# A change to a kernel

A Trainium2 kernel in Tile for eight cores. Each change is traced through the code before it is run; then its result is given, and at the end why.

## The inputs

From the reference program:

~~~python
D_MODEL = 1024
BATCH = 1
SEQ = 256
DEPTH = 1
RET_HEADS = 8
RET_QK_DIM = 64
RET_V_DIM = 128
RET_CHUNK = 128
ROPE_BASE = 10000.0
MOBA_HEADS = 8
MOBA_HEAD_DIM = 64
MOBA_BLOCK = 256
MOBA_TOPK = 3
MOBA_Q_CHUNK = 32
REL_BUCKETS = 32
REL_MAX_DIST = 2048
PEER_HEADS = 8
PEER_N_KEYS = 128
PEER_N_EXPERTS = PEER_N_KEYS * PEER_N_KEYS
PEER_QUERY_DIM = 256
PEER_TOPK = 16
PEER_TOKEN_CHUNK = 128
NORM_EPS = 1e-6
NEG_INF = -1e30
RET_QK_W = RET_HEADS * RET_QK_DIM
RET_V_W = RET_HEADS * RET_V_DIM
MOBA_W = MOBA_HEADS * MOBA_HEAD_DIM
IN_SIZES = (RET_QK_W, RET_QK_W, RET_V_W, RET_V_W, MOBA_W, MOBA_W, MOBA_W, D_MODEL, D_MODEL)
IN_WIDTH = sum(IN_SIZES)
kernel_name = "hybrid_retention_moba_peer_layer"
_drawn_inputs = setup_float32
def setup_float32(seed: int = 0) -> dict:
    key = jax.random.key(0)
    ks = jax.random.split(key, 14)
    f32 = jnp.float32
    nrm = lambda k, shape, scale: jax.random.normal(k, shape, f32) * scale
    return {
        "x": nrm(ks[0], (BATCH, SEQ, D_MODEL), 1.0),
        "mix_norm_g": 1.0 + nrm(ks[1], (DEPTH, D_MODEL), 0.1),
        "w_in": nrm(ks[2], (DEPTH, D_MODEL, IN_WIDTH), D_MODEL ** -0.5),
        "ret_w_branch": nrm(ks[3], (DEPTH, RET_V_W, D_MODEL), RET_V_W ** -0.5),
        "moba_q_gain": 1.0 + nrm(ks[4], (DEPTH, MOBA_HEAD_DIM), 0.1),
        "moba_k_gain": 1.0 + nrm(ks[5], (DEPTH, MOBA_HEAD_DIM), 0.1),
        "moba_w_branch": nrm(ks[6], (DEPTH, MOBA_W, D_MODEL), MOBA_W ** -0.5),
        "rel_bias": nrm(ks[7], (REL_BUCKETS, MOBA_HEADS), 0.5),
        "w_out": nrm(ks[8], (DEPTH, D_MODEL, D_MODEL), D_MODEL ** -0.5),
        "ffn_norm_g": 1.0 + nrm(ks[9], (DEPTH, D_MODEL), 0.1),
        "peer_w_q": nrm(ks[10], (DEPTH, D_MODEL, PEER_HEADS * PEER_QUERY_DIM), D_MODEL ** -0.5),
        "peer_sub_keys": nrm(ks[11], (DEPTH, PEER_HEADS, 2, PEER_N_KEYS, PEER_QUERY_DIM // 2), (PEER_QUERY_DIM // 2) ** -0.5),
        "peer_u": nrm(ks[12], (DEPTH, PEER_N_EXPERTS, D_MODEL), D_MODEL ** -0.5),
        "peer_v": nrm(ks[13], (DEPTH, PEER_N_EXPERTS, D_MODEL), D_MODEL ** -0.5),
    }
def setup_float32(seed=0):
    import zlib
    import numpy as np
    out = dict(_drawn_inputs(seed))
    spreads = {}
    factors = {'moba_q_gain': 6.11,
     'moba_k_gain': 5.314,
     'ffn_norm_g': 8.0,
     'peer_w_q': 3.923,
     'peer_sub_keys': 3.931,
     'peer_u': 4.33,
     'peer_v': 3.913}
    for name, (base, spread) in spreads.items():
        noise = np.random.default_rng([zlib.crc32(name.encode()), seed]).standard_normal(out[name].shape)
        drawn = base * np.exp(spread * noise) if base else spread * noise
        out[name] = __import__('jax').numpy.asarray(drawn.astype(out[name].dtype))
    for name, factor in factors.items():
        out[name] = (out[name] * factor).astype(out[name].dtype)
    return out
def setup_inputs():
    return {k: jnp.asarray(v).astype(jnp.bfloat16) for k, v in setup_float32(0).items()}
~~~

## The kernel

This version passes the check below.

~~~python
import math
import numpy as np
import ml_dtypes
import concourse.bass as bass
import concourse.tile as tile
from concourse import mybir
DT = mybir.dt
BF, F16, F32, U32, I32 = DT.bfloat16, DT.float16, DT.float32, DT.uint32, DT.int32
AF = mybir.ActivationFunctionType
OP = mybir.AluOpType
AX = mybir.AxisListType
ALL = ("core_a", "core_b", "hbm")
GROUPS = [list(range(8))]
EPS = 1e-6
NEG = -1e30
def input_shard_spec():
    return {
        "ret_w_branch": (None, None, ALL),
        "moba_w_branch": (None, None, ALL),
        "rel_bias": (None, ALL),
        "w_out": (None, None, ALL),
        "peer_w_q": (None, None, ALL),
        "peer_sub_keys": (None, ALL, None, None, None),
        "peer_u": (None, ALL, None),
        "peer_v": (None, ALL, None),
    }
def _tables():
    bf = ml_dtypes.bfloat16
    half = 32
    inv = np.float32(10000.0) ** (-np.arange(half, dtype=np.float32) / np.float32(half))
    ang = np.arange(256, dtype=np.float32)[:, None] * inv[None, :].astype(np.float32)
    c, s = np.cos(ang), np.sin(ang)
    rope = np.stack([np.concatenate([c, c], 1), np.concatenate([-s, s], 1)], 1)
    rope = rope.reshape(2, 128, 2, 64).transpose(1, 0, 2, 3)
    lg = np.log1p(-np.exp2(-5.0 - np.arange(8, dtype=np.float64)))
    rel = np.arange(256)[None, :] - np.arange(256)[:, None]
    dec = np.where(rel >= 0, np.exp(np.maximum(rel, 0)[None] * lg[:, None, None]), 0.0)
    dec = np.concatenate([dec[:, :128, :], dec[:, 128:, 128:]], 2) / 8
    n = np.arange(256)
    nf = np.maximum(n, 1).astype(np.float32)
    large = 16 + (np.log(nf / np.float32(16)) / np.float32(math.log(2048 / 16)) * np.float32(16)).astype(np.int32)
    bucket = np.where(n < 16, n, np.minimum(large, 31))
    oh = np.zeros((33, 384), np.float32)
    for m in range(384):
        if m <= 255:
            oh[bucket[255 - m], m] = 1
        else:
            oh[32, m] = 1
    eye = np.eye(128, dtype=np.float32)
    return dict(
        rope=np.ascontiguousarray(rope.astype(np.float16)),
        dec=dec.astype(np.float16),
        oh=oh.astype(bf),
        eye32=eye,
        eyes=np.stack([eye, eye[::-1]], 1).astype(bf),
        esel=np.concatenate([np.concatenate([np.zeros((128, 128 * c)), eye, np.zeros((128, 896 - 128 * c))], 1) for c in range(8)], 1).astype(bf),
        io16=np.tile(np.arange(128, dtype=np.float32), (128, 1)).astype(np.float16),
        iof=np.tile(np.arange(16, dtype=np.float32), (128, 1)),
    )
def kernel(tc, ins, outs):
    nc = tc.nc
    out = outs[0]
    tab = {k: nc.inline_tensor(v, name="tab_" + k) for k, v in _tables().items()}
    pid = nc.partition_id()
    ET = mybir.EngineType
    with (
        tc.sbuf_pool(name="big", bufs=1) as big,
        tc.sbuf_pool(name="wk", bufs=2) as wk,
        tc.sbuf_pool(name="ub", bufs=4) as ub,
        tc.psum_pool(name="tp", bufs=2) as tp,
        tc.psum_pool(name="mm", bufs=4) as mm,
        tc.psum_pool(name="pa", bufs=2) as pa,
        tc.tile_pool(name="dr", bufs=1, space=bass.MemoryType.DRAM) as dr,
        tc.manual_schedule(engines={ET.PE, ET.DVE, ET.Activation, ET.SP}),
    ):
        v, a, g, pe = nc.vector, nc.scalar, nc.gpsimd, nc.tensor
        def B(name, shape, dtype, tag=None):
            return big.tile(shape, dtype, name=name, tag=tag or name)
        def MM(name, shape=(128, 512), dtype=F32):
            return mm.tile(list(shape), dtype, name=name, tag="mm")
        def TP(name, shape, dtype):
            return tp.tile(list(shape), dtype, name=name, tag="tp")
        wz = B("wz", [128, 128], BF)
        v.memset(wz[:], 0.0)
        def warm(n):
            pwz = pa.tile([128, 512], F32, name="pwz", tag="pa")
            for _ in range(n):
                pe.matmul(pwz[:, 0:128], wz[:], wz[:], start=True, stop=True)
        warm(24)
        wrm = B("wrm", [128, 2], F32)
        v.memset(wrm[:], 0.0)
        a.activation(wrm[:, 1:2], wrm[:, 0:1], AF.Exp)
        x_sb = B("x_sb", [128, 2, 1024], BF)
        xv = ins["x"][0].rearrange("(a p) d -> p a d", p=128)
        eyes = B("eyes", [128, 2, 128], BF)
        oh = B("oh", [33, 384], BF)
        grow = B("grow", [11, 128], BF)
        v.memset(grow[:], 0.0)
        rb = B("rb", [33, 1], BF)
        v.memset(rb[32:33, :], NEG)
        nc.sync.dma_start(x_sb[:, 0, :], xv[:, 0, :])
        a.dma_start(eyes[:], tab["eyes"][:])
        a.dma_start(grow[0:8, :], ins["mix_norm_g"][0].rearrange("(k p) -> k p", p=128))
        nc.sync.dma_start(x_sb[:, 1, :], xv[:, 1, :])
        g.dma_start(rb[0:32, :], ins["rel_bias"][:])
        a.dma_start(oh[:], tab["oh"][:])
        g.dma_start(grow[8:9, :], ins["ffn_norm_g"][:, bass.ds(pid * 128, 128)])
        g.dma_start(grow[9:10, 0:64], ins["moba_q_gain"][:])
        g.dma_start(grow[10:11, 0:64], ins["moba_k_gain"][:])
        w_in = ins["w_in"][0].rearrange("(k p) n -> p k n", p=128)
        w_sb = B("w_sb", [128, 8, 832], BF, "t16")
        segs = [(3072, 64, 0), (3584, 64, 64), (0, 64, 128), (512, 64, 192), (4096, 64, 256),
                (1024, 128, 320), (2048, 128, 448), (4608, 128, 576), (5632, 128, 704)]
        def load_w(lo, hi):
            for src, wd, dst in segs[lo:hi]:
                nc.sync.dma_start(w_sb[:, :, dst:dst + wd], w_in[:, :, bass.ds(pid * wd + src, wd)])
        load_w(0, 2)
        w16 = B("w16", [1, 384], BF)
        wdram = dr.tile([1, 384], BF, name="wdram")
        hank = B("hank", [128, 256], BF)
        eye32 = B("eye32", [128, 128], F32)
        rope = B("rope", [128, 2, 2, 64], F16)
        dec = B("dec", [128, 384], F16)
        xo = B("xo", [128, 2, 128], BF)
        wr = B("wr", [128, 8, 128], BF)
        wm = B("wm", [128, 4, 128], BF)
        keys = B("keys", [128, 2, 128], BF)
        wq = B("wq", [128, 8, 256], BF)
        wo = B("wo", [128, 8, 128], BF)
        iof = B("iof", [128, 16], F32)
        io16 = B("io16", [128, 128], F16)
        iot = B("iot", [128, 128, 16], F16)
        u_in = ins["peer_u"][0].rearrange("(j p) d -> p j d", p=128)
        u_sb = {}
        v_sb = B("v_sb", [128, 16, 1024], BF)
        v_in = ins["peer_v"][0].rearrange("(j p) d -> p j d", p=128)
        gscr = dr.tile([1, 64], F16, name="gscr")
        ngate = [0]
        def gate(ap):
            n = ngate[0]
            ngate[0] += 1
            nc.sync.dma_start(gscr[0:1, 2 * n:2 * n + 2], ap)
        NQ = 1
        u_q = ins["peer_u"][0].rearrange("(c e j) (q x) -> c q j e x", c=8, j=32, q=4)
        def load_u(c):
            ut = ub.tile([128, 2, 1024], BF, name="u_sb")
            if c < NQ:
                for q in range(4):
                    nc.sync.dma_start(ut[q * 32:(q + 1) * 32].rearrange("p t (e x) -> p (t e) x", e=4), u_q[c, q])
            else:
                nc.sync.dma_start(ut[:], u_in[:, 2 * c:2 * c + 2, :])
            u_sb[c] = ut
        ident, anti = eyes[:, 0, :], eyes[:, 1, :]
        id16 = B("id16", [128, 128], F16)
        g.tensor_copy(id16[:], ident)
        ones32 = B("ones32", [128, 128], F32)
        g.memset(ones32[:], 1.0)
        onesb = B("onesb", [128, 1], BF)
        g.memset(onesb[:], 1.0)
        nhalf = B("nhalf", [128, 4], F32)
        g.memset(nhalf[:], -0.5)
        def prsqrt(ap, add):
            v.tensor_scalar(ap, ap, add, None, OP.add)
            g.tensor_tensor(ap, ap, nhalf[:, 0:2], OP.pow)
        ss = B("ss", [128, 2], F32)
        rstd = B("rstd", [128, 2], F32)
        rsh = B("rsh", [128, 2], F32)
        e2 = B("e2", [128, 2], F32)
        def xsq(t):
            junk = wk.tile([128, 1024], BF, name="junk", bufs=1)
            a.activation(junk[:], x_sb[:, t, :], AF.Square, scale=1.0 / 32, accum_out=ss[:, t:t + 1])
        xsq(0)
        xsq(1)
        g.tensor_scalar(rstd[:], ss[:], EPS, None, OP.add)
        g.tensor_tensor(rstd[:], rstd[:], nhalf[:, 0:2], OP.pow)
        xgs = [B("xg%d" % t, [128, 8, 128], F32, "xg%d" % t) for t in range(2)]
        xh = B("xh", [128, 8, 256], F16, "t4a")
        xl = B("xl", [128, 8, 256], F16, "t4b")
        pts = []
        pg = MM("pg", (128, 16), BF)
        gT = B("gT", [128, 16], F32)
        gT2 = B("gT2", [128, 16], F32)
        pe.transpose(pg[:, 0:8], grow[0:8, :], ident[0:8, 0:8])
        v.tensor_copy(gT[:, 0:8], pg[:, 0:8])
        for t in range(2):
            pt = TP("pt", [128, 8, 128], BF)
            for k in range(8):
                pe.transpose(pt[:, k, :], x_sb[:, t, k * 128:(k + 1) * 128], ident)
            pts.append(pt)
        pw = MM("pw")
        pe.matmul(pw[0:1, 0:384], rb[:], oh[:], start=True, stop=True)
        warm(10)
        for t in range(2):
            v.tensor_tensor(xgs[t][:], pts[t][:], gT[:, 0:8, None].to_broadcast([128, 8, 128]), OP.mult)
            a.copy(xh[:, :, t * 128:(t + 1) * 128], xgs[t][:])
        a.copy(w16[:], pw[0:1, 0:384])
        nc.sync.dma_start(eye32[:], tab["eye32"][:])
        load_w(2, 4)
        nc.sync.dma_start(rope[:], tab["rope"][:])
        load_w(4, 6)
        nc.sync.dma_start(wdram[:], w16[:])
        nc.sync.dma_start(dec[:], tab["dec"][bass.ds(pid, 1)].rearrange("a p n -> p (a n)"))
        load_w(6, 7)
        hs_ = wdram[:]
        nc.sync.dma_start(hank[:], bass.AP(tensor=hs_.tensor, offset=hs_.offset, ap=[[1, 128], [1, 256]]))
        load_w(7, 9)
        nc.sync.dma_start(xo[:], xv[:, :, bass.ds(pid * 128, 128)])
        nc.sync.dma_start(wr[:], ins["ret_w_branch"][0].rearrange("(p k) n -> p k n", k=8))
        nc.sync.dma_start(wm[:], ins["moba_w_branch"][0].rearrange("(p k) n -> p k n", k=4))
        nc.sync.dma_start(keys[:], ins["peer_sub_keys"][0, 0].rearrange("c n d -> n c d"))
        v.tensor_tensor(xl[:, :, 0:128], xgs[0][:], xh[:, :, 0:128], OP.subtract)
        v.tensor_scalar(e2[:], ss[:], EPS, EPS, OP.add, OP.mult)
        v.tensor_scalar(rsh[:], rstd[:], 0.5, None, OP.mult)
        v.tensor_tensor(xl[:, :, 128:256], xgs[1][:], xh[:, :, 128:256], OP.subtract)
        ts_ = [slice(t * 128, (t + 1) * 128) for t in range(2)]
        vv = B("vv", [128, 2, 192], F16)
        qkn = B("qkn", [128, 2, 128], F32)
        hq = [B("hq%d" % t, [128, 2], F32) for t in range(2)]
        rqk = B("rqk", [128, 2, 128], F16)
        psA = [MM("psA%d" % t) for t in range(2)]
        psBq = MM("psBq", (128, 2, 128))
        psBv = MM("psBv", (128, 2, 192))
        psBg = pa.tile([128, 2, 128], F32, name="psBg", tag="pa")
        def amm(t, src, start):
            for k in range(8):
                pe.matmul(psA[t][:, 0:128], src[:, k, ts_[t]], w_sb[:, k, 0:128], start=(start and k == 0), stop=(not start and k == 7))
        def bmm(ps, t, lo, hi):
            for k in range(8):
                pe.matmul(ps[:, t, :], xh[:, k, ts_[t]], w_sb[:, k, lo:hi], start=(k == 0), stop=(k == 7))
        diag = B("diag", [128, 2, 128], F32)
        gk = B("gk", [64, 1], F32)
        amm(0, xh, True)
        bmm(psBq, 0, 128, 256)
        a.activation(rqk[:, 0, :], psBq[:, 0, :], AF.Copy, scale=rstd[:, 0:1])
        amm(1, xh, True)
        pg2 = TP("pg2", (128, 16), BF)
        pe.transpose(pg2[:, 0:11], grow[:], ident[0:11, 0:11])
        v.tensor_copy(gT2[:, 0:11], pg2[:, 0:11])
        v.scalar_tensor_tensor(gk[:], gT2[0:64, 9:10], 0.125, gT2[0:64, 10:11], OP.mult, OP.mult)
        amm(0, xl, False)
        bmm(psBq, 1, 128, 256)
        def sqs(t):
            junk2 = wk.tile([128, 2, 64], F32, name="junk2")
            for c in range(2):
                a.activation(junk2[:, c, :], psA[t][:, c * 64:(c + 1) * 64], AF.Square, scale=0.125, accum_out=hq[t][:, c:c + 1])
        def hqp(t):
            v.tensor_scalar(hq[t][:], hq[t][:], e2[:, t:t + 1], None, OP.add)
            g.tensor_tensor(hq[t][:], hq[t][:], nhalf[:, 0:2], OP.pow)
        def qnorm(t):
            v.tensor_tensor(qkn[:, t, :].rearrange("p (c d) -> p c d", c=2),
                            psA[t][:, 0:128].rearrange("p (c d) -> p c d", c=2),
                            hq[t][:, :, None].to_broadcast([128, 2, 64]), OP.mult)
        m1 = B("m1", [128, 2, 2, 64], F32)
        m2 = B("m2", [128, 2, 2, 64], F32)
        rqk16 = B("rqk16", [128, 2, 2, 64], F16)
        def rotary(t, part):
            r3 = rqk[:, t, :].rearrange("p (c d) -> p c d", c=2)
            if part:
                v.tensor_tensor(rqk16[:, t], m1[:, t], m2[:, t], OP.add)
                return
            v.tensor_tensor(m1[:, t], r3, rope[:, t, 0:1, :].to_broadcast([128, 2, 64]), OP.mult)
            for h in range(2):
                o_, i_ = slice(h * 32, h * 32 + 32), slice(32 - h * 32, 64 - h * 32)
                v.tensor_tensor(m2[:, t, :, o_], r3[:, :, i_], rope[:, t, 1:2, o_].to_broadcast([128, 2, 32]), OP.mult)
        rotary(0, 0)
        sqs(0)
        a.activation(rqk[:, 1, :], psBq[:, 1, :], AF.Copy, scale=rstd[:, 1:2])
        amm(1, xl, False)
        rotary(0, 1)
        hqp(0)
        sqs(1)
        qT = B("qT", [64, 256], F32)
        kT = B("kT", [64, 256], F32)
        rT = B("rT", [64, 2, 256], F16)
        prt = TP("prt", [128, 2, 256], F16)
        pq = TP("pqk", [128, 2, 256], F32)
        def qkT(t):
            for c in range(2):
                pe.transpose(pq[0:64, c, ts_[t]], qkn[:, t, c * 64:(c + 1) * 64], eye32[:])
            a.copy(qT[:, ts_[t]], pq[0:64, 0, ts_[t]])
            v.tensor_scalar(kT[:, ts_[t]], pq[0:64, 1, ts_[t]], gk[:], None, OP.mult)
        def rtT(t):
            for c in range(2):
                pe.transpose(prt[0:64, c, ts_[t]], rqk16[:, t, c, :], id16[:])
            a.copy(rT[:, :, ts_[t]], prt[0:64, :, ts_[t]])
        rtT(0)
        bmm(psBv, 0, 256, 448)
        rotary(1, 0)
        hqp(1)
        qnorm(0)
        rotary(1, 1)
        qkT(0)
        rtT(1)
        qnorm(1)
        a.activation(vv[:, 0, :], psBv[:, 0, :], AF.Copy, scale=rstd[:, 0:1])
        qkT(1)
        psr = pa.tile([128, 512], F32, name="psr", tag="pa")
        rs16 = B("rs16", [128, 384], F16)
        pe.matmul(psr[:, 0:256], rT[:, 1, 0:128], rT[:, 0, :], start=True, stop=True)
        pe.matmul(psr[:, 256:384], rT[:, 1, 128:256], rT[:, 0, 128:256], start=True, stop=True)
        psS = [MM("psS%d" % t) for t in range(2)]
        def logits(t):
            n = 128 * (t + 1)
            pe.matmul(psS[t][:, 0:n], qT[:, t * 128:(t + 1) * 128], kT[:, 0:n], start=True, stop=False)
            pe.matmul(psS[t][:, 0:n], anti, hank[:, 256 - n:256], start=False, stop=True)
        nms = [wk.tile([128, 1], F32, name="nm") for _ in range(2)]
        zs = [wk.tile([128, 1], F32, name="z") for _ in range(2)]
        p32s = [wk.tile([128, 256], F32, name="p32") for _ in range(2)]
        p16s = [wk.tile([128, 256], F16, name="p16") for _ in range(2)]
        def smax(t):
            v.tensor_reduce(nms[t][:], psS[t][:, 0:128 * (t + 1)], AX.X, OP.max, negate=True)
        def sexp(t):
            n = 128 * (t + 1)
            a.activation(p32s[t][:, 0:n], psS[t][:, 0:n], AF.Exp, bias=nms[t][:], accum_out=zs[t][:])
        def snorm(t):
            n = 128 * (t + 1)
            v.reciprocal(zs[t][:], zs[t][:])
            v.tensor_scalar(p16s[t][:, 0:n], p32s[t][:, 0:n], zs[t][:], None, OP.mult)
        v.tensor_tensor(rs16[:], psr[:, 0:384], dec[:], OP.mult)
        logits(0)
        smax(0)
        sexp(0)
        logits(1)
        bmm(psBv, 1, 256, 448)
        a.activation(vv[:, 1, :], psBv[:, 1, :], AF.Copy, scale=rstd[:, 1:2])
        smax(1)
        sexp(1)
        snorm(0)
        pso = psr[:, 0:256].rearrange("p (t c) -> p t c", t=2)
        pe.matmul(pso[:, 0, :], rs16[:, 0:128], vv[:, 0, 64:192], start=True, stop=True)
        pe.matmul(pso[:, 1, :], rs16[:, 128:256], vv[:, 0, 64:192], start=True, stop=False)
        pe.matmul(pso[:, 1, :], rs16[:, 256:384], vv[:, 1, 64:192], start=False, stop=True)
        bmm(psBg, 0, 448, 576)
        bmm(psBg, 1, 448, 576)
        psG = [MM("psG%d" % c) for c in range(2)]
        def gates(c):
            for k in range(8):
                pe.matmul(psG[c][:, 0:256], w_sb[:, k, 576 + c * 128:704 + c * 128], xh[:, k, :], start=(k == 0), stop=(k == 7))
        gates(0)
        gates(1)
        mvar = B("mvar", [128, 2, 2], F32)
        for t in range(2):
            st = wk.tile([128, 6], F32, name="st")
            v.bn_stats(st[:], pso[:, t, :])
            v.bn_aggr(mvar[:, t, :], st[:])
        prsqrt(mvar[:, :, 1], EPS)
        snorm(1)
        th = B("th", [128, 2, 128], F32)
        s1 = B("s1", [128, 2, 128], F32)
        for t in range(2):
            a.activation(th[:, t, :], psBg[:, t, :], AF.Tanh, scale=rsh[:, t:t + 1])
        for t in range(2):
            a.activation(diag[:, t, :], eye32[:], AF.Copy, scale=rstd[:, t:t + 1])
        pT = B("pT", [128, 3, 128], F16)
        ptp = TP("ptp", [128, 3, 128], F16)
        for t in range(2):
            for j in range(t + 1):
                pe.transpose(ptp[:, t + j, :], p16s[t][:, j * 128:(j + 1) * 128], id16[:])
        v.tensor_copy(pT[:], ptp[:])
        po = MM("po")
        pe.matmul(po[0:64, 0:128], vv[:, 0, 0:64], pT[:, 0, :], start=True, stop=True)
        pe.matmul(po[0:64, 128:256], vv[:, 0, 0:64], pT[:, 1, :], start=True, stop=False)
        pe.matmul(po[0:64, 128:256], vv[:, 1, 0:64], pT[:, 2, :], start=False, stop=True)
        atT = B("atT", [64, 256], F16)
        a.copy(atT[:], po[0:64, 0:256])
        for t in range(2):
            v.scalar_tensor_tensor(s1[:, t, :], th[:, t, :], 1.0, psBg[:, t, :], OP.add, OP.mult)
        prb = TP("prb", [128, 256], F32)
        for t in range(2):
            pe.matmul(prb[:, t * 128:(t + 1) * 128], ones32[:], diag[:, t, :], start=True, stop=True)
        rbc = B("rbc", [128, 256], F32)
        a.copy(rbc[:], prb[:])
        grT = B("grT", [128, 256], F16)
        pgr = TP("pgr", [128, 2, 128], F16)
        gr = B("gr", [128, 2, 128], F16)
        on = B("on", [128, 2, 128], F32)
        for t in range(2):
            v.scalar_tensor_tensor(on[:, t, :], pso[:, t, :], mvar[:, t, 0:1], s1[:, t, :], OP.subtract, OP.mult)
        for t in range(2):
            v.tensor_scalar(gr[:, t, :], on[:, t, :], mvar[:, t, 1:2], rsh[:, t:t + 1], OP.mult, OP.mult)
            pe.transpose(pgr[:, t, :], gr[:, t, :], id16[:])
        v.tensor_copy(grT[:], pgr[:].rearrange("p a b -> p (a b)"))
        gate(grT[0:1, 0:2])
        nc.sync.dma_start(wq[:], ins["peer_w_q"][0].rearrange("(k p) n -> p k n", p=128))
        nc.sync.dma_start(wo[:], ins["w_out"][0].rearrange("(p k) n -> p k n", k=8))
        nc.sync.dma_start(io16[:], tab["io16"][:])
        nc.sync.dma_start(iof[:], tab["iof"][:])
        warm(20)
        gath_r = B("gath_r", [128, 8, 256], F16, "t4c")
        gath_a = B("gath_a", [128, 4, 256], F16, "t4d")
        with tc.collective(replica_groups=GROUPS, shared_outs=[gath_a[:], gath_r[:]], sems=2, stream="e1") as cc:
            cc.remote_dma_broadcast_einops(gath_a[:], atT[:], remote_sem=cc.sems[0], repeat="R (m k) f -> S (R m) k f", sizes=dict(k=4))
            cc.remote_dma_broadcast_einops(gath_r[:], grT[:], remote_sem=cc.sems[1], repeat="R (m k) f -> S (R m) k f", sizes=dict(k=8))
            cc.wait_inc(cc.sems[0], 16, acquire=[gath_a[:]])
            cc.wait_inc(cc.sems[1], 16, acquire=[gath_r[:]])
        tg = B("tg", [128, 2, 256], F32)
        for c in range(2):
            v.tensor_tensor(tg[:, c, :], psG[c][:, 0:256], rbc[:], OP.mult)
            a.activation(tg[:, c, :], tg[:, c, :], AF.Tanh, scale=0.5)
        xoT = B("xoT", [128, 256], F32)
        xog = B("xog", [128, 256], F32)
        gho = B("gho", [128, 1], F32)
        pxo = TP("pxo", [128, 256], BF)
        for t in range(2):
            pe.transpose(pxo[:, t * 128:(t + 1) * 128], xo[:, t, :], ident)
        a.copy(xoT[:], pxo[:])
        a.activation(xog[:], pxo[:], AF.Copy, scale=gT2[:, 8:9])
        a.activation(wrm[:, 1:2], wrm[:, 0:1], AF.Gelu)
        v.tensor_scalar(gho[:], gT2[:, 8:9], 0.5, None, OP.mult)
        uT = B("uT", [128, 4, 2048], F32)
        uTb = uT[:].bitcast(BF).rearrange("p q (e s) -> p q s e", s=2)
        def utrans(j, eng):
            ptu = TP("ptu", [128, 4, 128], F32)
            for q in range(4):
                pe.transpose(ptu[:, q, :], u_sb[j // 2][:, j % 2, :].bitcast(F32).rearrange("p (m y) -> p y m", y=4)[:, q], eye32[:])
            (v.tensor_copy if eng is v else a.copy)(uT[:, :, j * 128:(j + 1) * 128], ptu[:])
        def utq(j):
            v.transpose(uT[:, :, j * 128:(j + 1) * 128].rearrange("p b (e j) -> p e b j", e=4),
                        u_sb[j // 2][:, j % 2, :].bitcast(F32).rearrange("p (e i b) -> p e b i", e=4, b=4))
        keysT = B("keysT", [128, 2, 128], BF)
        wqT = B("wqT", [128, 2, 1024], BF)
        wqk = B("wqk", [128, 8, 256], F16)
        ptk = TP("ptk", [128, 2, 128], BF)
        for c in range(2):
            pe.transpose(ptk[:, c, :], keys[:, c, :], ident)
        v.tensor_copy(keysT[:], ptk[:])
        psy, psz = MM("psy"), MM("psz")
        for r in range(4):
            pe.matmul(psz[:, 0:256], wm[:, r, :], gath_a[:, r, :], start=(r == 0), stop=(r == 3))
        for r in range(8):
            pe.matmul(psy[:, 0:256], wr[:, r, :], gath_r[:, r, :], start=(r == 0), stop=(r == 7))
        mb_ = B("mb_", [128, 256], F32)
        ma_ = B("ma_", [128, 256], F32)
        m16 = B("m16", [128, 256], F16)
        v.scalar_tensor_tensor(mb_[:], tg[:, 1, :], 1.0, psz[:, 0:256], OP.add, OP.mult)
        v.scalar_tensor_tensor(ma_[:], tg[:, 0, :], 1.0, psy[:, 0:256], OP.add, OP.mult)
        v.tensor_tensor(m16[:], ma_[:], mb_[:], OP.add)
        gath_m = B("gath_m", [128, 8, 256], F16, "t4a")
        with tc.collective(replica_groups=GROUPS, shared_outs=[gath_m[:]], sems=1, stream="e2") as cc:
            cc.remote_dma_broadcast_einops(gath_m[:], m16[:], remote_sem=cc.sems[0], repeat="R (m k) f -> S (R m) k f", sizes=dict(k=8))
            cc.wait_inc(cc.sems[0], 16, acquire=[gath_m[:]])
        gate(m16[0:1, 0:2])
        load_u(0)
        for c in range(2):
            ptq = TP("ptq", [128, 8, 128], BF)
            for k in range(8):
                pe.transpose(ptq[:, k, :], wq[:, k, c * 128:(c + 1) * 128], ident)
            (v.tensor_copy if c else a.copy)(wqT[:, c, :], ptq[:].rearrange("p k d -> p (k d)"))
        warm(12)
        px = MM("px")
        for r in range(8):
            pe.matmul(px[:, 0:256], wo[:, r, :], gath_m[:, r, :], start=(r == 0), stop=(r == 7))
        warm(16)
        x2 = B("x2", [128, 256], F32)
        x2h = B("x2h", [128, 256], F16)
        sq = B("sq", [128, 256], BF)
        pay = B("pay", [128, 256], F16)
        pss_ = B("pss_", [128, 2], F32)
        v.scalar_tensor_tensor(pay[:], px[:, 0:256], gho[:], xog[:], OP.mult, OP.add)
        v.scalar_tensor_tensor(x2[:], px[:, 0:256], 0.5, xoT[:], OP.mult, OP.add)
        a.activation(sq[:], x2[:], AF.Square, scale=1.0 / 32)
        pss2 = MM("pss2", (128, 2))
        for t in range(2):
            pe.matmul(pss2[:, t:t + 1], sq[:, t * 128:(t + 1) * 128], onesb[:], start=True, stop=True)
        v.tensor_scalar(pss_[:], pss2[:], EPS / 8, None, OP.add)
        gx = B("gx", [128, 8, 256], F16, "t4b")
        gxf = gx[:]
        gss = B("gss", [128, 8, 2], F32)
        with tc.collective(replica_groups=GROUPS, shared_outs=[gx[:], gss[:]], sems=2, stream="e2b") as cc:
            cc.remote_dma_broadcast_einops(gx[:], pay[:], remote_sem=cc.sems[0], repeat="R (k x) f -> S (R k) x f", sizes=dict(x=8))
            cc.remote_dma_broadcast_einops(gss[:], pss_[:], remote_sem=cc.sems[1], repeat="R p f -> S p R f")
            cc.wait_inc(cc.sems[0], 16, acquire=[gx[:]])
            cc.wait_inc(cc.sems[1], 16, acquire=[gss[:]])
        for k2 in range(4):
            ps = MM("pwk", (128, 2, 256))
            for kk in range(2):
                for c in range(2):
                    k = k2 * 2 + kk
                    pe.matmul(ps[:, kk, c * 128:(c + 1) * 128], wqT[:, c, :].rearrange("p (m x) -> p x m", x=8)[:, k], keysT[:, c, :],
                              start=True, stop=True)
            a.copy(wqk[:, k2 * 2:k2 * 2 + 2, :], ps[:])
        gate(pss_[0:1, 0:1].bitcast(F16))
        for c in range(1, 8):
            load_u(c)
        esel = B("esel", [128, 1024], BF)
        nc.sync.dma_start(esel[:], tab["esel"][:, bass.ds(pid * 1024, 1024)])
        a.copy(x2h[:], x2[:])
        for j in range(2):
            utq(j)
        warm(14)
        r2 = B("r2", [128, 2], F32)
        v.tensor_reduce(r2[:], gss[:].rearrange("p r t -> p t r"), AX.X, OP.add)
        g.tensor_tensor(r2[:], r2[:], nhalf[:, 0:2], OP.pow)
        psc = [pa.tile([128, 512], F32, name="psc%d" % t, tag="pa") for t in range(2)]
        def scores(t):
            for k in range(8):
                pe.matmul(psc[t][:, 0:256], gxf[:, k, t * 128:(t + 1) * 128], wqk[:, k, :], start=(k == 0), stop=(k == 7))
        scores(0)
        warm(12)
        diag2 = B("diag2", [128, 2, 128], F32, "diag")
        for t in range(2):
            v.tensor_scalar(diag2[:, t, :], eye32[:], r2[:, t:t + 1], None, OP.mult)
        prb2 = TP("prb2", [128, 256], F32)
        for t in range(2):
            pe.matmul(prb2[:, t * 128:(t + 1) * 128], ones32[:], diag2[:, t, :], start=True, stop=True)
        r2bc = B("r2bc", [128, 256], F16)
        a.copy(r2bc[:], prb2[:])
        h2 = B("h2", [128, 8, 256], F16, "t4c")
        scores(1)
        utrans(2, a)
        idxT = [B("idxT%d" % t, [16, 8, 3, 16], F16) for t in range(2)]
        idx = [B("idx%d" % t, [128, 3, 16], F16) for t in range(2)]
        tk = [dict() for _ in range(2)]
        def topk_a(t):
            ps = psc[t]
            top = wk.tile([128, 2, 16], F32, name="top")
            tix = wk.tile([128, 2, 16], U32, name="tix")
            tif = wk.tile([128, 2, 16], F32, name="tif")
            srs = [wk.tile([128, 128], F32, name="sr%d" % c) for c in range(2)]
            sc = [ps[:, c * 128:(c + 1) * 128] for c in range(2)]
            for c in range(2):
                v.max(top[:, c, 0:8], sc[c])
            for c in range(2):
                v.match_replace(srs[c][:], top[:, c, 0:8], sc[c], -3e38)
            for c in range(2):
                v.max(top[:, c, 8:16], srs[c][:])
            if t == 0:
                for k in range(0, 8, 2):
                    v.tensor_tensor(h2[:, k:k + 2, :], gxf[:, k:k + 2, :], r2bc[:, None, :].to_broadcast([128, 2, 256]), OP.mult)
            cand = wk.tile([128, 16, 16], F32, name="cand")
            v.tensor_tensor(cand[:], top[:, 0, :, None].to_broadcast([128, 16, 16]),
                            top[:, 1, None, :].to_broadcast([128, 16, 16]), OP.add)
            for c in range(2):
                v.max_index(tix[:, c, 0:8], top[:, c, 0:8], sc[c])
                v.max_index(tix[:, c, 8:16], top[:, c, 8:16], srs[c][:])
            v.tensor_copy(tif[:], tix[:])
            tk[t].update(tif=tif, cand=cand)
        def topk_m(t):
            cand = tk[t]["cand"]
            cf = cand[:].rearrange("p a b -> p (a b)")
            cr = wk.tile([128, 256], F32, name="cr")
            fin = wk.tile([128, 16], F32, name="fin")
            pos = wk.tile([128, 16], U32, name="pos")
            dlt = wk.tile([128, 16], F32, name="dlt")
            th2 = wk.tile([128, 16], F32, name="th2")
            rsc = wk.tile([128, 1], F32, name="rsc")
            v.max(fin[:, 0:8], cf)
            v.tensor_scalar(rsc[:], r2[:, t:t + 1], 0.5, None, OP.mult)
            v.match_replace(cr[:], fin[:, 0:8], cf, -3e38)
            v.max_index(pos[:, 0:8], fin[:, 0:8], cf)
            v.max(fin[:, 8:16], cr[:])
            v.tensor_scalar(dlt[:], fin[:], fin[:, 0:1], None, OP.subtract)
            v.max_index(pos[:, 8:16], fin[:, 8:16], cr[:])
            tk[t].update(pos=pos, th2=th2, dlt=dlt, rsc=rsc)
        def topk_b(t):
            tif, pos, th2 = (tk[t][n] for n in ("tif", "pos", "th2"))
            pk = wk.tile([128, 3, 16], F32, name="pk")
            ab = wk.tile([128, 2, 16], U32, name="ab")
            abf = wk.tile([128, 2, 16], F32, name="abf")
            z = wk.tile([128, 1], F32, name="z2")
            ex = wk.tile([128, 16], F32, name="ex")
            eq = [wk.tile([128, 16, 16], F32, name="eq") for _ in range(2)]
            v.tensor_scalar(ab[:, 0, :], pos[:], 4, None, OP.logical_shift_right)
            v.tensor_scalar(ab[:, 1, :], pos[:], 15, None, OP.bitwise_and)
            v.tensor_scalar(ex[:], th2[:], -1.0, 1.0, OP.mult, OP.add)
            v.tensor_copy(abf[:], ab[:])
            v.reciprocal(ex[:], ex[:])
            for c in range(2):
                v.tensor_tensor(eq[c][:], abf[:, c, :, None].to_broadcast([128, 16, 16]),
                                iof[:, None, :].to_broadcast([128, 16, 16]), OP.is_equal)
            v.scalar_tensor_tensor(ex[:], th2[:], 1.0, ex[:], OP.add, OP.mult, accum_out=z[:])
            for c in range(2):
                v.tensor_tensor(eq[c][:], eq[c][:], tif[:, c, None, :].to_broadcast([128, 16, 16]), OP.mult)
            v.reciprocal(z[:], z[:])
            v.tensor_reduce(pk[:, 0, :], eq[0][:], AX.X, OP.add)
            v.tensor_scalar(pk[:, 2, :], ex[:], z[:], None, OP.mult)
            v.tensor_reduce(pk[:, 1, :], eq[1][:], AX.X, OP.add)
            tk[t]["pk"] = pk
        def topk_t(t):
            a.activation(tk[t]["th2"][:], tk[t]["dlt"][:], AF.Tanh, scale=tk[t]["rsc"][:])
        def topk_c(t):
            pti = TP("pti", (128, 512), F32)
            for q in range(3):
                pe.transpose(pti[0:16, q * 128:(q + 1) * 128], tk[t]["pk"][:, q, :], eye32[:])
            a.copy(idxT[t][:].rearrange("k s q t -> k q s t"),
                   pti[0:16, 0:384].rearrange("k (q s t) -> k q s t", q=3, s=8))
            with tc.collective(replica_groups=GROUPS, shared_outs=[idx[t][:].rearrange("p q t -> p (q t)")], sems=1, stream="e3%d" % t) as cc:
                cc.remote_dma_broadcast_einops(idx[t][:].rearrange("p q t -> p (q t)"), idxT[t][:].rearrange("k s q t -> k (s q t)"),
                                               remote_sem=cc.sems[0], rearrange="R k (S f) -> S (R k) f")
                cc.wait_inc(cc.sems[0], 16, acquire=[idx[t][:].rearrange("p q t -> p (q t)")])
        AT = B("AT", [128, 16, 256], F16, "t16")
        def uphase(j0, j1):
            for j in range(j0, j1):
                ps = MM("psu")
                for k in range(8):
                    pe.matmul(ps[:, 0:256], uTb[:, k // 2, k % 2, j * 128:(j + 1) * 128], h2[:, k, :], start=(k == 0), stop=(k == 7))
                a.activation(AT[:, j, :], ps[:, 0:256], AF.Gelu)
        P1 = [B("P1%d" % t, [128, 128, 16], F16, "xg%d" % t) for t in range(2)]
        P2 = [B("P2%d" % t, [128, 128, 16], F16, ("x_sb", "wqT")[t]) for t in range(2)]
        gs = [B("gs%d" % t, [128, 8, 16, 16], F16, ("t4d", "t4a")[t]) for t in range(2)]
        grx = [B("grx%d" % t, [128, 8, 16, 16], F16, ("wq", "grx1")[t]) for t in range(2)]
        HT = [B("HT%d" % t, [128, 16, 128], F16, ("t4b", "t4d")[t]) for t in range(2)]
        def onehot(t, q):
            sl = slice(q * 8, q * 8 + 8)
            ib = [idx[t][:, n, None, sl].to_broadcast([128, 128, 8]) for n in range(3)]
            v.tensor_tensor(P1[t][:, :, sl], iot[:, :, sl], ib[0], OP.is_equal)
            v.tensor_tensor(P2[t][:, :, sl], iot[:, :, sl], ib[1], OP.is_equal)
            v.tensor_tensor(P1[t][:, :, sl], P1[t][:, :, sl], ib[2], OP.mult)
        def gphase(t, q):
            gv = gs[t][:].rearrange("p c j t -> p t (c j)")
            ps = MM("psg", (128, 4, 128))
            for i in range(4):
                pe.matmul(ps[:, i, :], P2[t][:, :, q * 4 + i], P1[t][:, :, q * 4 + i], start=True, stop=True)
            a.copy(gv[:, q * 4:q * 4 + 4, :], ps[:])
        def exch4(t):
            o_, i_ = [q[t][:].rearrange("p c j t -> p c (j t)") for q in (grx, gs)]
            with tc.collective(replica_groups=GROUPS, shared_outs=[o_], sems=1, stream="e4%d" % t) as cc:
                cc.remote_dma_broadcast_einops(o_, i_, remote_sem=cc.sems[0], rearrange="R p S f -> S p R f")
                cc.wait_inc(cc.sems[0], 16, acquire=[o_])
        def hphase(t, j0=0, j1=16):
            for j in range(j0, j1, 4):
                v.tensor_tensor(HT[t][:, j:j + 4, :].rearrange("p j (r t) -> p j r t", r=8),
                                AT[:, j:j + 4, t * 128:(t + 1) * 128].rearrange("p j (r t) -> p j r t", r=8),
                                grx[t][:, :, j:j + 4, :].rearrange("p r j t -> p j r t"), OP.mult)
        accs = {}
        pieces = {(t, h): (h * 512, 512, 0) for t in range(2) for h in range(2)}
        pieces[1, 1] = (512, 384, 0)
        pieces[1, 2] = (896, 128, 1)
        def vmm(t, h, j0, j1):
            lo, w, _ = pieces[t, h]
            if j0 == 0:
                accs[t, h] = pa.tile([128, 512], F32, name="ac", tag="pa")
                pe.matmul(accs[t, h][:, 0:w], x2h[:, t * 128:(t + 1) * 128], esel[:, lo:lo + w], start=True, stop=False)
            for j in range(j0, j1):
                pe.matmul(accs[t, h][:, 0:w], HT[t][:, j, :], v_sb[:, j, lo:lo + w], start=False, stop=(j == 15))
        def vout(t, h):
            lo, w, direct = pieces[t, h]
            part = wk.tile([128, 512], BF, name="part")
            a.copy(part[:, 0:w], accs[t, h][:, 0:w])
            if direct:
                ri = B("rid", [128, 8, w], BF, "wr")[:]
            else:
                ri = wk.tile([128, 512], BF, name="ri")[:, 0:w].rearrange("p (r c) -> p r c", r=8)
            with tc.collective(replica_groups=GROUPS, shared_outs=[ri], sems=1, stream="e5%d%d" % (t, h)) as cc:
                if direct:
                    cc.remote_dma_broadcast_einops(ri, part[:, 0:w], remote_sem=cc.sems[0], repeat="R p c -> S p R c")
                else:
                    cc.remote_dma_broadcast_einops(ri, part[:, 0:w], remote_sem=cc.sems[0], rearrange="R p (S c) -> S p R c")
                cc.wait_inc(cc.sems[0], 16, acquire=[ri])
            accs[t, h] = ri
        def tail(t, h):
            lo, w, direct = pieces[t, h]
            ri = accs[t, h]
            c = w if direct else w // 8
            ps = MM("prd", (128, c))
            for r in range(8):
                pe.matmul(ps[:], ident, ri[:, r, :], start=(r == 0), stop=(r == 7))
            red = wk.tile([128, 128], BF, name="red")
            v.tensor_copy(red[:, 0:c], ps[:])
            if direct:
                nc.sync.dma_start(out[0, t * 128:(t + 1) * 128, lo:lo + w], red[:, 0:c])
                return
            fo = wk.tile([128, 512], BF, name="fo")[:, 0:w].rearrange("p (r c) -> p r c", r=8)
            with tc.collective(replica_groups=GROUPS, shared_outs=[fo], sems=1, stream="e6%d%d" % (t, h)) as cc:
                cc.remote_dma_broadcast_einops(fo, red[:, 0:c], remote_sem=cc.sems[0], repeat="R p c -> S p R c")
                cc.wait_inc(cc.sems[0], 16, acquire=[fo])
            nc.sync.dma_start(out[0, t * 128:(t + 1) * 128, lo:lo + w], fo.rearrange("p r c -> p (r c)"))
        topk_a(0)
        topk_m(0)
        def uu(j):
            uphase(j, j + 1)
            if j + 3 < 16:
                utrans(j + 3, a)
            if j < 4:
                a.copy(iot[:, j * 32:(j + 1) * 32, :], io16[:, j * 32:(j + 1) * 32, None].to_broadcast([128, 32, 16]))
        def load_v(c):
            nc.sync.dma_start(v_sb[:, 2 * c:2 * c + 2, :], v_in[:, 2 * c:2 * c + 2, :])
        load_v(0)
        load_v(1)
        uu(0)
        uu(1)
        topk_t(0)
        topk_b(0)
        uu(2)
        uu(3)
        topk_c(0)
        gate(idx[0][0:1, 0, 0:2])
        for c in range(2, 5):
            load_v(c)
        topk_a(1)
        for j in range(4, 8):
            uu(j)
        for q in range(2):
            onehot(0, q)
        gphase(0, 0)
        gphase(0, 1)
        topk_m(1)
        uu(8)
        uu(9)
        topk_t(1)
        gphase(0, 2)
        gphase(0, 3)
        exch4(0)
        gate(gs[0][0:1, 7, 15, 14:16])
        load_v(5)
        topk_b(1)
        for j in range(10, 14):
            uu(j)
        topk_c(1)
        gate(idxT[1][0:1, 7, 2, 0:2])
        load_v(6)
        load_v(7)
        hphase(0, 0, 12)
        uu(14)
        uu(15)
        onehot(1, 0)
        hphase(0, 12, 16)
        onehot(1, 1)
        vmm(0, 0, 0, 16)
        vout(0, 0)
        for q in range(4):
            gphase(1, q)
        exch4(1)
        vmm(0, 1, 0, 16)
        vout(0, 1)
        hphase(1)
        tail(0, 0)
        vmm(1, 0, 0, 16)
        vout(1, 0)
        tail(0, 1)
        vmm(1, 1, 0, 16)
        vout(1, 1)
        tail(1, 0)
        vmm(1, 2, 0, 16)
        vout(1, 2)
        tail(1, 1)
        tail(1, 2)
~~~

## The check

Each version is built for the chip and then run in the instruction-level simulator with its race detector on. The run must end, and the outputs must be finite and agree with the reference within bounds. A version can fail by a data race, a semaphore race, a deadlock, NaN or inf, wrong values, a read of memory that it has not written, or a refusal by the build. The simulator fills memory that was never written with NaN and refuses most reads of bytes that still belong to an earlier tile. Tile gives a tile its slot at its first write; tiles of one tag take their slots in the order in which the code first writes them, while other ready work may be reordered; a deadlock over slots is found when the kernel is built.

## Change 1, to the kernel above

~~~diff
--- before.py
+++ after.py
@@ -273,12 +273,14 @@
         kT = B("kT", [64, 256], F32)
         rT = B("rT", [64, 2, 256], F16)
         prt = TP("prt", [128, 2, 256], F16)
-        pq = TP("pqk", [128, 2, 256], F32)
-        def qkT(t):
-            for c in range(2):
-                pe.transpose(pq[0:64, c, ts_[t]], qkn[:, t, c * 64:(c + 1) * 64], eye32[:])
-            a.copy(qT[:, ts_[t]], pq[0:64, 0, ts_[t]])
-            v.tensor_scalar(kT[:, ts_[t]], pq[0:64, 1, ts_[t]], gk[:], None, OP.mult)
+        pq = [TP("pqk0", [128, 256], F32), MM("pqk1", (128, 256))]
+        def qkT(t, part):
+            if part == 0:
+                for c in range(2):
+                    pe.transpose(pq[c][0:64, ts_[t]], qkn[:, t, c * 64:(c + 1) * 64], eye32[:])
+                a.copy(qT[:, ts_[t]], pq[0][0:64, ts_[t]])
+            else:
+                v.tensor_scalar(kT[:, ts_[t]], pq[1][0:64, ts_[t]], gk[:], None, OP.mult)
         def rtT(t):
             for c in range(2):
                 pe.transpose(prt[0:64, c, ts_[t]], rqk16[:, t, c, :], id16[:])
@@ -289,15 +291,20 @@
         hqp(1)
         qnorm(0)
         rotary(1, 1)
-        qkT(0)
+        warm(4)
+        qkT(0, 0)
         rtT(1)
+        a.activation(vv[:, 0, :], psBv[:, 0, :], AF.Copy, scale=rstd[:, 0:1])
+        bmm(psBv, 1, 256, 448)
         qnorm(1)
-        a.activation(vv[:, 0, :], psBv[:, 0, :], AF.Copy, scale=rstd[:, 0:1])
-        qkT(1)
+        qkT(0, 1)
+        qkT(1, 0)
+        qkT(1, 1)
         psr = pa.tile([128, 512], F32, name="psr", tag="pa")
         rs16 = B("rs16", [128, 384], F16)
         pe.matmul(psr[:, 0:256], rT[:, 1, 0:128], rT[:, 0, :], start=True, stop=True)
         pe.matmul(psr[:, 256:384], rT[:, 1, 128:256], rT[:, 0, 128:256], start=True, stop=True)
+        a.activation(vv[:, 1, :], psBv[:, 1, :], AF.Copy, scale=rstd[:, 1:2])
         psS = [MM("psS%d" % t) for t in range(2)]
         def logits(t):
             n = 128 * (t + 1)
@@ -316,16 +323,13 @@
             n = 128 * (t + 1)
             v.reciprocal(zs[t][:], zs[t][:])
             v.tensor_scalar(p16s[t][:, 0:n], p32s[t][:, 0:n], zs[t][:], None, OP.mult)
+        logits(0)
         v.tensor_tensor(rs16[:], psr[:, 0:384], dec[:], OP.mult)
-        logits(0)
         smax(0)
         sexp(0)
         logits(1)
-        bmm(psBv, 1, 256, 448)
-        a.activation(vv[:, 1, :], psBv[:, 1, :], AF.Copy, scale=rstd[:, 1:2])
         smax(1)
         sexp(1)
-        snorm(0)
         pso = psr[:, 0:256].rearrange("p (t c) -> p t c", t=2)
         pe.matmul(pso[:, 0, :], rs16[:, 0:128], vv[:, 0, 64:192], start=True, stop=True)
         pe.matmul(pso[:, 1, :], rs16[:, 128:256], vv[:, 0, 64:192], start=True, stop=False)
@@ -336,14 +340,13 @@
         def gates(c):
             for k in range(8):
                 pe.matmul(psG[c][:, 0:256], w_sb[:, k, 576 + c * 128:704 + c * 128], xh[:, k, :], start=(k == 0), stop=(k == 7))
-        gates(0)
-        gates(1)
         mvar = B("mvar", [128, 2, 2], F32)
         for t in range(2):
             st = wk.tile([128, 6], F32, name="st")
             v.bn_stats(st[:], pso[:, t, :])
             v.bn_aggr(mvar[:, t, :], st[:])
         prsqrt(mvar[:, :, 1], EPS)
+        snorm(0)
         snorm(1)
         th = B("th", [128, 2, 128], F32)
         s1 = B("s1", [128, 2, 128], F32)
@@ -365,6 +368,7 @@
         a.copy(atT[:], po[0:64, 0:256])
         for t in range(2):
             v.scalar_tensor_tensor(s1[:, t, :], th[:, t, :], 1.0, psBg[:, t, :], OP.add, OP.mult)
+        gates(0)
         prb = TP("prb", [128, 256], F32)
         for t in range(2):
             pe.matmul(prb[:, t * 128:(t + 1) * 128], ones32[:], diag[:, t, :], start=True, stop=True)
@@ -385,7 +389,7 @@
         nc.sync.dma_start(wo[:], ins["w_out"][0].rearrange("(p k) n -> p k n", k=8))
         nc.sync.dma_start(io16[:], tab["io16"][:])
         nc.sync.dma_start(iof[:], tab["iof"][:])
-        warm(20)
+        gates(1)
         gath_r = B("gath_r", [128, 8, 256], F16, "t4c")
         gath_a = B("gath_a", [128, 4, 256], F16, "t4d")
         with tc.collective(replica_groups=GROUPS, shared_outs=[gath_a[:], gath_r[:]], sems=2, stream="e1") as cc:
~~~

### Trace

1. The diff, hunk by hunk.
 - `pq` was one tag-"tp" tile `[128, 2, 256]` F32. It becomes `TP("pqk0", [128, 256], F32)` and `MM("pqk1", (128, 256))`. `qkT` splits into part 0 (transposes and the `qT` copy) and part 1 (the `kT` scale).
 - New order: `warm(4)` (tag "pa"), `qkT(0, 0)`, `rtT(1)`, the `vv[:, 0]` activation, `bmm(psBv, 1, ...)`, `qnorm(1)`, `qkT(0, 1)`, `qkT(1, 0)`, `qkT(1, 1)`.
 - The `vv[:, 1]` activation moves up behind the two `psr` matmuls.
 - `logits(0)` goes before the `rs16` multiply. The old `bmm(psBv, 1)` and `vv[:, 1]` places are emptied. `snorm(0)` moves behind `prsqrt`.
 - `gates(0)` moves behind `s1`, after `po`. `gates(1)` replaces `warm(20)`.

2. Shapes of the split. `pe.transpose(pq[c][0:64, ts_[t]], qkn[:, t, c * 64:(c + 1) * 64], eye32[:])` takes F32 `[128, 64]` into `[64, 128]`. `MM` defaults to F32, so both outputs carry the input's dtype. Each tile has 1024 bytes per partition and is padded to one bank. The pools keep 2 + 4 + 2 = 8 banks. `kT` reads `pq[1][0:64, ts_[t]]`, the old content of `pq[0:64, 1, ...]`. VectorE takes one PSUM tensor and the SBUF pointer scalar `gk[:]`, which `scalar_tensor_tensor(gk[:], ...)` wrote earlier. Legal, with the same values.

3. Does the extra tile in tag "mm" (4 slots) close a cycle? First writes in code order are pg, pw, psA0, psBq, psA1, psBv, pqk1, psS0, psS1, po, psG0, psG1, psz, psy. Taken in rotation:
 - pg 0, pw 1, psA0 2, psBq 3.
 - psA1 takes 0 after `v.tensor_copy(gT[:, 0:8], ...)`; psBv takes 1 after `a.copy(w16[:], ...)`.
 - pqk1 takes 2, which needs psA0's last reader, `qnorm(0)`. That stands before `qkT(0, 0)` and does not depend on it.
 - psS0 takes 3, released by the `rqk[:, 1, :]` activation.
 - psS1 takes 0, released by `qnorm(1)`, which stands before `logits`.
 - po takes 1, released by the `vv[:, 1, :]` activation, now before `logits(0)`.
 - psG0 takes 2, released by `qkT(1, 1)`.
 - psG1 takes 3, released by `sexp(0)`. psz takes 0 after `sexp(1)`, psy takes 1 after `a.copy(atT[:], ...)`.
 Every release precedes the write that needs it. Under another choice of free slot at pqk1, only psA1 and psBv are still held by later readers, so psA0 and psBq are available. At psz, psG0 and psG1 are held until `tg`, which leaves two slots for psz and psy. No cycle here.

4. `psG` is still created before `po`, although `po` is now written first. Could that reserve slots early? A tile gets its slot at its first write, so creation order does not bind; the walk in step 3 used write order.

5. Tag "pa" has two slots: warm(24) 0, warm(10) 1, warm(4) 0, psr 1, psBg 0. `psBg` is created early but first written at `bmm(psBg, 0, 448, 576)`, after `psr`. The `pwz` tiles have no readers; their matmuls alone hold them. With `warm(20)` gone, the next tile is that of `warm(12)`, after `psr` is last read by `on` and `psBg` by `s1`; both stand earlier. Tag "tp" keeps its order pt, pt, pg2, prt, pqk0, ptp, prb, so nothing shifts there.

6. Can PE, ScalarE and VectorE, held in code order, wait on each other in the rewritten stretch?
 - PE: warm(4), transposes c=0 and c=1 of t=0 (after `qnorm(0)`), `rtT(1)` (after `rotary(1, 1)`), `bmm(psBv, 1)`, transposes of t=1 (after `qnorm(1)`), the psr matmuls, `logits(0)`.
 - ScalarE: qT half 0, rT half 1, `vv[:, 0]`, qT half 1, `vv[:, 1]`, `sexp(0)`.
 - VectorE: `qnorm(0)`, `rotary(1, 1)`, `qnorm(1)`, kT half 0, kT half 1, `rs16`, `smax(0)`.
 `qnorm(1)` needs psA1 and `hqp(1)`, both earlier. kT half 0 needs only the t=0 transposes. Every dependence points to an earlier line.

7. Bank sharing. PE writes t=1 columns of pqk0 and pqk1 while ScalarE or VectorE could be reading t=0 columns of the same banks. The Trainium skill's PSUM page makes this a collision even for different addresses. The readers `a.copy(qT[:, ts_[t]], ...)` for t=0 and `qkT(0, 1)` are traced before `qkT(1, 0)`, and Tile serializes same-bank accesses of two engines within one tensor. This orders transposes behind both reads, and the t=1 reads behind the transposes.

8. `bmm(psBv, 1, 256, 448)` moved up into the bank that holds `psBv[:, 0, :]` (2 × 192 × 4 = 1536 bytes). Its k=0 matmul has `start=True`. The Trainium skill's PSUM page says this clears written bits for the whole bank and quadrants, not data. Does t=0 still accumulate then? Its group ended at k=7 before `qkT(0, 0)`, and the `vv[:, 0]` activation is traced before this bmm, so the same-bank dependency orders the read first. On trips k=0, 4 and 7 of t=1, only columns 192 to 383 are written. No partial sum is lost.

9. Who writes what the moved reads consume? `vv[:, 1]` reads psBv after `bmm(psBv, 1)`, and the pso matmuls read it later. `logits(0)` reads qT and kT columns 0 to 127, from `qkT(0, 0)` and `qkT(0, 1)`; `logits(1)` reads all 256, from t=1 too. `rs16` reads psr 0 to 383 and still stands before `pe.matmul(pso[:, 0, :], ...)` overwrites columns 0 to 127. It also precedes both pso matmuls as their input.

10. `snorm(0)` now follows `sexp(0)`, `sexp(1)`, bn_stats and `prsqrt`. `zs`, `p32s` and `p16s` are two tiles each in wk tags with two bufs, so t=0 is not recycled meanwhile. The first transposes of `p16s[t]` come after both snorms. Nothing reads them sooner.

11. The late gates read `w_sb` columns 576 to 831 and `xh`. `xh` shares tag "t4a" with `gath_m`, which peer cores write in stream "e2". Could a peer write before `gates(1)` ends? `gates(1)` stands before e1 and before `shared_outs=[gath_m[:]]`, and the slot is released only after all accessors of `xh`. `w_sb`'s tag "t16" goes to `AT`, first written much later. `psG[c]` is read by `tg` after e1, hence after both gates. Each psG has its own bank, with k=0 starting and k=7 stopping.

12. Weighing: arithmetic is the same as before; banks, order and the warm-up calls change. No slot cycle, unordered access, illegal operand or unwritten read emerged. The riskiest new access is PE's write of `pq[1]` for t=1 beside VectorE's read for t=0; the `qkT(0, 1)` line placed before `qkT(1, 0)` closes it. The forecast is a pass.

Verdict before the run: it passes the check (chance of passing: 94 in 100).

### Result

The version passed the check.

## Why change 1 passed

A near version deadlocked:

~~~text
concourse.bass_interp.DeadlockException: Deadlock detected!
Tile gath_m_581 (needed by I-583, InstRemoteDMABroadcastHostgenTriggerAnt from kernel.py::444) is waiting for a slot of tag 't4a' of pool 'big' (bufs=1); all of that tag's slots are held by xh_209.
Tile pwz_461 (needed by I-462, InstMatmult from kernel.py::88) is waiting for a slot of tag 'pa' of pool 'pa' (bufs=2); all of that tag's slots are held by psBg_281, psr_403.
If the tiles on a line above must be live at the same time, raise bufs= for their tag or give some of them another tag.
[cut]
~~~

From that version to this one:

~~~diff
--- before.py
+++ after.py
@@ -349,5 +349,4 @@
         snorm(0)
         snorm(1)
-        warm(10)
         th = B("th", [128, 2, 128], F32)
         s1 = B("s1", [128, 2, 128], F32)
~~~

The easiest place to break is the two-slot tag "pa". `psr` takes one slot at its first matmul and is held until `on` reads `pso`. `psBg` takes the other at `bmm(psBg, 0, 448, 576)` and is held until the `s1` line reads it. Between that bmm and the last PE transpose into `ptp`, which the `s1` line, the earlier of those two last reads, waits for through the `pT` copy ahead of it, no third "pa" tile may be written first.

The near version did that: its only differing line, `warm(10)`, stood after `snorm(1)` and before `th`, `s1` and `on`. Its message says `pwz_461` waits for a slot of tag 'pa' held by `psBg_281, psr_403`. The engines keep code order. PE stops at that matmul, and the later PE transposes into `ptp` and the `po` matmuls never issue. ScalarE then stalls at `atT`. VectorE stalls at `v.tensor_copy(pT[:], ptp[:])`, ahead of `s1` and `on`, so neither slot is freed. The second line, `gath_m_581` waiting for `xh_209`, likely follows: `gates(0)` and `gates(1)`, which read `xh`, stand behind the stopped matmul.

In this version the next "pa" tile is that of `warm(12)` after `ptq`, where `s1` and `on` already stand earlier. The added `warm(4)` precedes both `psr` and `psBg`. The slot rule is the one stated under "The check"; the waiting tile and the holders come from the message.

On a chip. No chip run of this version is shown, and a pass in the simulator leaves that open.

The trace in hindsight. The forecast was right. Step 5 decided it: it walks tag "pa", notes that `psBg` is first written after `psr`, and places `warm(12)` after both tiles' last reads. The near version's message names exactly this tag and these holders.

Step 4 uses the rule stated under "The check", and the pass agrees with it without testing it alone: `psBg`, created early, is likewise first written only after `warm(4)`. Step 11 checked the other waiting tile, `gath_m` against `xh`, and the pass settles that the late gates release `xh`. Step 12 named the `pq[1]` bank as riskiest; that access is closed by its line, but the near run shows "pa" was the tighter place. Step 3's count of tag "mm" holds on recount.

Step 9 is wrong in two details that do not change the verdict. `logits(1)` reads all 256 columns of `kT` but only columns 128 to 255 of `qT`, and `rs16` feeds three matmuls into `pso`, not two.

To carry over. When matmuls or warm-up calls are moved or added around tiles of a two-slot PSUM tag under manual engine order, list that tag's first writes and check that each third tile comes after, in code order, the last reads of an earlier holder and everything those reads wait for.
